# A change to a kernel

A Trainium2 kernel in raw Bass. Each change is traced through the code before it is run; then its result is given, and at the end why.

## The inputs

From the reference program:

~~~python
D_MODEL = 1024
BATCH = 1
SEQ = 256
DEPTH = 1
D_CONV = D_MODEL
CONV_WIDTH = 31
N_HEADS = 8
HEAD_DIM = 64
V_DIM = 2 * HEAD_DIM
ROT_DIM = HEAD_DIM // 4
ROPE_THETA = 500000.0
Q_BLOCK = 128
QK_W = N_HEADS * 2 * HEAD_DIM
V_W = N_HEADS * V_DIM
N_EXPERTS = 32
TOP_K = 4
D_FF = D_MODEL
SWIGLU_ALPHA = 1.702
SWIGLU_LIMIT = 7.0
EPS = 1e-6
IN_COLS = 2 * D_CONV + 2 * QK_W + V_W + 2 * D_MODEL
kernel_name = 'hybrid_conformer_diffattn_moe_block'
_drawn_inputs = setup_inputs
def setup_inputs(seed: int = 0) -> dict:
    key = jax.random.key(seed)
    ks = jax.random.split(key, 32)
    f32 = jnp.float32
    L = DEPTH
    def nrm(k, shape, scale):
        return jax.random.normal(k, shape, f32) * scale
    return {
        'x': nrm(ks[0], (BATCH, SEQ, D_MODEL), 1.0),
        'c': nrm(ks[1], (BATCH, D_MODEL), 1.0),
        'positions': (jnp.arange(SEQ, dtype=jnp.int32)[None, :]
                      + jax.random.randint(ks[2], (BATCH, 1), 0, 1024, dtype=jnp.int32)),
        'w_ada': nrm(ks[3], (L, D_MODEL, 6 * D_MODEL), 0.5 * D_MODEL ** -0.5),
        'b_ada': nrm(ks[4], (L, 6 * D_MODEL), 0.02),
        'norm1_g': 1.0 + nrm(ks[5], (L, D_MODEL), 0.1),
        'w_in': nrm(ks[6], (L, D_MODEL, IN_COLS), D_MODEL ** -0.5),
        'conv_w': nrm(ks[7], (L, CONV_WIDTH, D_CONV), CONV_WIDTH ** -0.5),
        'conv_b': nrm(ks[8], (L, D_CONV), 0.02),
        'conv_ln_g': 1.0 + nrm(ks[9], (L, D_CONV), 0.1),
        'conv_ln_b': nrm(ks[10], (L, D_CONV), 0.02),
        'w_conv_out': nrm(ks[11], (L, D_CONV, D_MODEL), D_CONV ** -0.5),
        'b_conv_out': nrm(ks[12], (L, D_MODEL), 0.02),
        'q_norm_g': 1.0 + nrm(ks[13], (L, HEAD_DIM), 0.1),
        'k_norm_g': 1.0 + nrm(ks[14], (L, HEAD_DIM), 0.1),
        'lambda_q1': nrm(ks[15], (L, HEAD_DIM), 0.1),
        'lambda_k1': nrm(ks[16], (L, HEAD_DIM), 0.1),
        'lambda_q2': nrm(ks[17], (L, HEAD_DIM), 0.1),
        'lambda_k2': nrm(ks[18], (L, HEAD_DIM), 0.1),
        'subln_g': 1.0 + nrm(ks[19], (L, V_DIM), 0.1),
        'w_attn_out': nrm(ks[20], (L, V_W, D_MODEL), V_W ** -0.5),
        'b_gate': nrm(ks[21], (L, 2 * D_MODEL), 0.02),
        'w_o': nrm(ks[22], (L, D_MODEL, D_MODEL), D_MODEL ** -0.5),
        'norm2_g': 1.0 + nrm(ks[23], (L, D_MODEL), 0.1),
        'w_router': nrm(ks[24], (L, D_MODEL, N_EXPERTS), D_MODEL ** -0.5),
        'b_router': nrm(ks[25], (L, N_EXPERTS), 0.01),
        'w_up': nrm(ks[26], (L, N_EXPERTS, D_MODEL, 2 * D_FF), D_MODEL ** -0.5),
        'b_up': nrm(ks[27], (L, N_EXPERTS, 2 * D_FF), 0.02),
        'w_down': nrm(ks[28], (L, N_EXPERTS, D_FF, D_MODEL), D_FF ** -0.5),
        'b_down': nrm(ks[29], (L, N_EXPERTS, D_MODEL), 0.02),
    }
def setup_inputs(seed=0):
    import zlib
    import numpy as np
    out = dict(_drawn_inputs(seed))
    spreads = {}
    factors = {'conv_b': 6.231,
     'conv_ln_g': 3.539,
     'conv_ln_b': 8.0,
     'b_conv_out': 6.887,
     'q_norm_g': 4.637,
     'k_norm_g': 5.349,
     'lambda_q1': 6.327,
     'lambda_k1': 8.0,
     'lambda_q2': 6.476,
     'lambda_k2': 8.0,
     'subln_g': 2.964,
     'b_gate': 8.0,
     'b_router': 4.571,
     'b_up': 8.0,
     'b_down': 8.0}
    for name, (base, spread) in spreads.items():
        noise = np.random.default_rng([zlib.crc32(name.encode()), seed]).standard_normal(out[name].shape)
        drawn = base * np.exp(spread * noise) if base else spread * noise
        out[name] = __import__('jax').numpy.asarray(drawn.astype(out[name].dtype))
    for name, factor in factors.items():
        out[name] = (out[name] * factor).astype(out[name].dtype)
    return out
~~~

## The kernel

This version passes the check below. Parts that the changes do not touch are left out, as marked.

~~~python
import math
from contextlib import ExitStack
import concourse.bass as bass
from concourse import mybir
F32 = mybir.dt.float32
BF16 = mybir.dt.bfloat16
I32 = mybir.dt.int32
U32 = mybir.dt.uint32
ALU = mybir.AluOpType
ACT = mybir.ActivationFunctionType
AX = mybir.AxisListType.X
P = 128
T = 256
TT = T // P
D = 1024
KD = D // P
NB = 512
HEADS = 8
HD = 64
VD = 128
ROT = 16
HALF = ROT // 2
THETA = 500000.0
TAPS = 31
PAD = TAPS - 1
EXPERTS = 32
TOPK = 4
SLOTS = 32
UCOLS = 64
GROUPS = P // SLOTS
CHUNKS = 6
EPS = 1e-6
PARTS = 5
MEAN_AT, VAR_AT = 2, 4
ALPHA = 1.702
LIMIT = 7.0
LAM_INIT = 0.2
SUBLN = 1.0 - LAM_INIT
BLOCKF = KD * NB
RING = 6
NSLOT = 11
GATE_SLOT, VALUE_SLOT, HEAD_SLOT, CONV_SLOT, SMALL_SLOT = 6, 7, 8, 9, 10
SLOT_ORDER = (0, VALUE_SLOT, 1, HEAD_SLOT, 2, 3, CONV_SLOT, GATE_SLOT, 4, 5, SMALL_SLOT)
MASKED = -1e30
ROUTED = 4096.0
TWO_PI = 6.283185307179586
TWO_PI_HI = 6.28125
TWO_PI_MID = 0.0019350051879882812
TWO_PI_LO = 3.0199159819567e-07
ROUND = 12582912.0
PI_F = 3.1415925
def build(nc, x, c, positions, w_ada, b_ada, norm1_g, w_in, conv_w, conv_b, conv_ln_g, conv_ln_b,
# ... lines 53 to 55 left out
    with ctx:
        def sb(name, shape, dt=F32):
            return ctx.enter_context(nc.sbuf_tensor(name, shape, dt))
        def sem(name):
            return ctx.enter_context(nc.semaphore(name))
        W = sb("weights", [P, NSLOT * BLOCKF])
        def slot(i, a=0, b=BLOCKF):
            return W[:, BLOCKF * i + a:BLOCKF * i + b]
        x_tok = sb("x_tok", [P, TT, D])
# ... lines 65 to 67 left out
        ident = sb("ident", [P, P])
# ... lines 69 to 76 left out
        def small(shape, dt=F32):
            nonlocal carved
            size = math.prod(shape[1:])
            width = (size + 1) // 2 if dt == BF16 else size
            flat = W[0:shape[0], BLOCKF * SMALL_SLOT + carved:BLOCKF * SMALL_SLOT + carved + width]
            carved += width
            assert carved <= BLOCKF
            flat = flat if dt == F32 else flat.bitcast(dt)
            if len(shape) == 2:
                return flat
            names = "abc"[:len(shape) - 1]
            return flat.rearrange(f"p ({' '.join(names)}) -> p {' '.join(names)}", **dict(zip(names, shape[1:])))
# ... lines 89 to 108 left out
        area_q = buf_d[:, :, :].rearrange("p a b -> p (a b)")
        area_k = u_conv[:, :, :].rearrange("p a b -> p (a b)")
        Cmb = area_q[:, 0:T]
        xgT = area_q[:, T:2 * T].rearrange("p (r s) -> p r s", r=2)
        act = area_q[:, 512:768]
        actT = area_q[:, 768:1024].rearrange("p (r s) -> p r s", r=2)
        xg = area_q[:, 1024:1280]
        combT = area_q[0:EXPERTS, 512:512 + T]
        rankT = area_q[0:EXPERTS, 768:768 + T // 2].bitcast(BF16)
        ubase = area_q[0:EXPERTS, 896:896 + UCOLS // 2].bitcast(BF16)
        onehot_b = area_q[0:3 * EXPERTS, 928:928 + UCOLS // 2].bitcast(BF16)
        u_end = area_q[0:3 * EXPERTS, 960:960 + UCOLS]
        oe = area_q[:, 1536:2048]
        pick = area_k[:, 0:TT * SLOTS].rearrange("p (t s) -> p t s", t=TT)
        pickw = area_k[:, 64:64 + TT * P].rearrange("p (t s) -> p t s", t=TT)
        junk = area_k[:, 64:64 + NB]
        lgT_sb = area_k[:, 64:64 + T]
        lg = area_k[:, 320:384].rearrange("p (t e) -> p t e", t=TT)
        onehot = area_k[0:3 * EXPERTS, 384:384 + UCOLS]
        place_s = area_k[:, 448:448 + P].rearrange("p (g s) -> p g s", g=GROUPS)
        sel = area_k[0:3 * EXPERTS, 576:576 + SLOTS // 2].bitcast(BF16)
        glu = area_k[:, 592:848]
        comb4 = glu.rearrange("p (k e) -> p k e", e=EXPERTS)
        lin = area_k[:, 848:1104]
        sg = area_k[:, 1104:1360]
        upos = area_k[:, 1360:1488].rearrange("p (t u) -> p t u", t=TT)
        uwt = area_k[:, 1488:1616].rearrange("p (t u) -> p t u", t=TT)
        gate1 = area_k[:, 592:592 + D]
        gate2 = area_k[:, 1616:1616 + NB]
        xg_scale, xg_shift = (area_k[:, 2128 + KD * i:2128 + KD * i + KD].rearrange("p (g r) -> p r g", r=2) for i in range(2))
        rstd2 = area_k[:, 2144:2144 + TT]
        ebias = late[0:3 * EXPERTS, :].bitcast(BF16)
        ebias_f, ebias_r = (slot(HEAD_SLOT, D * i, D * i + D)[0:3 * EXPERTS, :] for i in range(2))
        modrow2 = late[:, 0:2 * NB].rearrange("p (a n) -> p a n", a=2)
        modrow = modrow2[:, 0, :]
# ... lines 144 to 191 left out
        iota_s = small([P, GROUPS, SLOTS])
        tri = small([EXPERTS, 2, 3, EXPERTS], BF16)
        m_col = small([EXPERTS, 2], BF16)
        ecol = small([3 * EXPERTS, 10])
        PS = [ctx.enter_context(nc.psum_tensor(f"bank{i}", [P, NB], F32)) for i in range(8)]
        UP, GX, DOWN, TR = PS[0], PS[1], PS[2], PS[3]
        Y = [[PS[4], PS[5]], [PS[6], PS[7]]]
        blk_full = [sem(f"blk_full{i}") for i in range(RING)]
        w_full = [sem(f"w_full{i}") for i in range(NSLOT)]
        chunk_used = [sem(f"chunk{j}_used") for j in range(CHUNKS)]
        in_c, in_x, in_rows, in_cols, in_small, in_bias, in_moe, in_eb, in_rows2 = (
            sem(n) for n in ("in_c", "in_x", "in_rows", "in_cols", "in_small", "in_bias", "in_moe",
                             "in_eb", "in_rows2"))
# ... lines 205 to 228 left out
        mod_ready, ebias_ready, conv_sum = (sem(n) for n in ("mod_ready", "ebias_ready", "conv_sum"))
        pick_ready, pickw_ready, sel_ready, gathered, xs_ready, xt_done, xm_ready, cmb_ready = (
            sem(n) for n in ("pick_ready", "pickw_ready", "sel_ready", "gathered", "xs_ready", "xt_done", "xm_ready", "cmb_ready"))
        glu_ready, sg_ready, act_ready, t_done, actT_ready, oe_ready, combined = (
            sem(n) for n in ("glu_ready", "sg_ready", "act_ready", "t_done", "actT_ready", "oe_ready", "combined"))
        UP_DONE, DOWN_DONE = chunk_used[3], chunk_used[5]
        out_left, out_right, stored, u_step = sem("out_left"), sem("out_right"), sem("stored"), sem("u_step")
        def block_of(w, col):
            return w[0, :, col:col + NB].rearrange("(k p) n -> p k n", p=P)
        def ada_block(col, i):
            return w_ada[0, :, col:col + 4 * NB].rearrange("(p k) n -> p k n", k=KD)[:, 2 * i:2 * i + 2, :]
        FIRST_ADA, FIRST_CONV = (0, 2, 3, 5), (1, 4)
# ... lines 241 to 260 left out
        SHIFT = (RING - len(blocks)) % RING
        def place(n):
            return (n + SHIFT) % RING
        def blk(n, k=KD):
            return W[:, place(n) * BLOCKF:(place(n) + 1) * BLOCKF].rearrange("p (k n) -> p k n", k=k)
        def first_ada(i, m):
            n, col = FIRST_ADA[i], D * m + T * i
            return (n, blk(n)[:, :, T * m:T * m + T], w_ada[0, :, col:col + T].rearrange("(p k) n -> p k n", k=KD))
        def first_conv(i):
            return blk(FIRST_CONV[i // 2], 8)[:, 4 * (i % 2):4 * (i % 2) + 4, :].rearrange("p (k h) n -> p k h n", h=2)
        def parts_of(n):
            return 0 if n in FIRST_CONV else 2 if n < CONV0 + 4 else 1
        loads_before = [sum(parts_of(m) for m in range(n + 1) if place(m) == place(n)) for n in range(len(blocks))]
        used = {}
        def used_by(n, use):
            used[n] = (bank_full[use % 4], use // 4 + 1)
        def chunk_slot(e, j):
            return (CHUNKS * e + j) % NSLOT
        def chunk_landed(e, j):
            return 16 * ((CHUNKS * e + j) // NSLOT + 1)
        def wslot(e, j):
            return slot(SLOT_ORDER[chunk_slot(e, j)])
        def up_chunk(e, g):
            return wslot(e, g).rearrange("p (r n) -> p r n", r=2)
        def down_chunk(e, h):
            return wslot(e, 4 + h).rearrange("p (g r n) -> p g r n", g=2, r=2)
        def up_group(flat, g):
            return flat.rearrange("p (h c b q) -> p h b c q", h=2, b=2, q=4)[:, g // 2, g % 2, :, :]
# ... lines 289 to 305 left out
        CONV_USE = use_of["conv", 4] - 4
        QK_USE = use_of["qk", 0]
        V_USE = [use_of["v", i] for i in range(4)]
        QKT_USE = use_of["qkT", 0]
        ADA_USE = [use_of["ada", 0], use_of["ada", 1]]
        YC_USE = [use_of["y_conv", i] for i in range(4)]
        OT_USE = use_of["oT", 0]
        YA_USE = use_of["y_attn", 0]
        WO_USE = use_of["w_o", 0]
        M2T_USE = [use_of["mod2T", i] for i in range(2)]
        X1T_USE = [use_of["x1T", i] for i in range(4)]
        LGT_USE, LG_USE, RK_USE, GA_USE, END_USE, CT_USE = (
# ... lines 318 to 320 left out
        MEAN_USE, VAR_USE = use_of["mean", 0], use_of["var", 0]
        def gate_use(h):
            return use_of["gate", h]
        def aT_use(h):
            return use_of["aT", h]
        def o_use(h):
            return use_of["o", h]
# ... lines 328 to 345 left out
        def bank(use):
            return PS[use % 4]
        def conv_bank(k):
            return PS[4 + k] if k < 4 else bank(CONV_USE + k)
        def full(eng, use):
            eng.wait_ge(bank_full[use % 4], use // 4 + 1)
        def freed(eng, use):
            eng.wait_ge(bank_free[use % 4], use // 4 + 1)
        def fill(pe, use):
            if use >= 4:
                pe.wait_ge(bank_free[use % 4], use // 4)
        block = ctx.enter_context(nc.Block())
        @block.sync
        def _(sp):
            sp.dma_start(cT[:], c.rearrange("b (p k) -> p (b k)", k=KD)).then_inc(in_c, 16)
            sp.dma_start(x_tok[:], x[0].rearrange("(t p) d -> p t d", p=P)).then_inc(in_x, 16)
            for i in range(4):
                for m in range(2):
                    n, dst, src = first_ada(i, m)
                    sp.dma_start(dst, src).then_inc(blk_full[place(n)], 16)
                for h in range(2):
                    src = w_in[0, T * i:T * i + T, D * h:D * h + NB].rearrange("(k p) n -> p k n", p=P)
                    sp.dma_start(first_conv(i)[:, :, h, :], src).then_inc(conv_in[i], 16)
                if i == 0:
                    sp.wait_ge(zeroed, 1)
                    for m in range(2):
                        rows = b_ada[0, D * m:D * m + D].rearrange("(i j c) -> j i c", i=4, j=2)
                        dst = ada_bias[64 * m:64 * m + 64:32, 0, :].rearrange("j (i c) -> j i c", i=4)
                        sp.dma_start(dst, rows).then_inc(in_rows, 16)
            for n, src in enumerate(blocks):
                if n < RING:
                    continue
                sp.wait_ge(*used[n - RING])
                dst = blk(n, src.shape[1])
                for half in range(parts_of(n)):
# ... lines 381 to 383 left out
            def load_chunk(e, j):
                if j < 4:
                    src = w_up[0, e, 2 * P * j:2 * P * j + 2 * P, :].rearrange("(p r) n -> p (r n)", r=2)
                    dst = wslot(e, j)
                else:
                    src = w_down[0, e, NB * (j - 4):NB * (j - 4) + NB, :].rearrange("(p r) n -> p (r n)", r=4)
                    dst = wslot(e, j)
                sp.dma_start(dst, src).then_inc(w_full[chunk_slot(e, j)], 16)
            sp.wait_ge(*used[COUT0])
            load_chunk(0, 0)
            full(sp, OT_USE + 3)
            load_chunk(0, 1)
            sp.wait_ge(*used[COUT0 + 1])
            load_chunk(0, 2)
            sp.wait_ge(ebias_ready, 3 * PARTS)
            load_chunk(0, 3)
            for i in range(2):
                sp.wait_ge(*used[AOUT0 + i])
                load_chunk(0, 4 + i)
            full(sp, YA_USE + 3)
            load_chunk(1, 0)
            sp.wait_ge(mixed, 4)
            load_chunk(1, 1)
            for i in range(2):
                sp.wait_ge(*used[WO0 + i])
                load_chunk(1, 2 + i)
            sp.wait_ge(ends_ready, 1)
            sp.wait_ge(units_full, 1)
            load_chunk(1, 4)
            for e in range(EXPERTS - 1):
                end = sp.value_load(unit_ends[0:1, e:e + 1], min_val=e + 1, max_val=UCOLS - 1)
                for j in range(CHUNKS):
                    n = CHUNKS * e + j + NSLOT
                    if n < CHUNKS * EXPERTS:
                        sp.wait_ge(chunk_used[j], end)
                        load_chunk(n // CHUNKS, n % CHUNKS)
            for tt in range(TT):
                sp.wait_ge(out_left, tt + 1)
                sp.dma_start(out[0, tt * P:(tt + 1) * P, 0:NB], x_tok[:, tt, 0:NB]).then_inc(stored, 16)
            sp.wait_ge(stored, 16 * 2 * TT)
        @block.gpsimd
        def _(pool):
            g = nc.gpsimd
            n = 0
            def step(ins):
                nonlocal n
                n += 1
                ins.then_inc(made, 1)
                pool.wait_ge(made, n)
# ... lines 433 to 465 left out
            def part(ins, sem_, n):
                ins.then_inc(sem_, 1)
                pool.wait_ge(sem_, n)
            def parts(dst, src, rest, sem_, n):
                part(g.tensor_copy(dst[0:96, :], src[0:96, :]), sem_, n + 1)
                part(g.tensor_tensor(rest[0:96, :], src[0:96, :], dst[0:96, :], ALU.subtract), sem_, n + 2)
                for q in (1, 2):
                    rows = slice(32 * q, 32 * q + 32)
                    part(g.tensor_copy(dst[rows, :], rest[rows, :]), sem_, n + 2 + q)
                part(g.tensor_tensor(dst[64:96, :], rest[64:96, :], dst[64:96, :], ALU.subtract), sem_, n + PARTS)
# ... lines 476 to 484 left out
            for piece in range(3):
# ... lines 486 to 489 left out
                if piece == 0:
                    pool.wait_ge(swish_ready, KD)
                    for i in range(2):
                        for q in range(4):
                            pool.dma_start(gate1[32 * q:32 * q + 32, NB * i:NB * i + NB],
                                           modrow2[32 * i:32 * i + 32, 0, :]).then_inc(mod_ready, 16)
                        for q in range(2):
                            pool.dma_start(gate2[64 * i + 32 * q:64 * i + 32 * q + 32, :],
                                           modrow2[64 + 32 * i:96 + 32 * i, 1, :]).then_inc(mod_ready, 16)
                    pool.wait_ge(mod_ready, 16 * 12)
                pool.wait_ge(in_eb, 48 * (piece + 1))
                parts(dst, ebias_f, ebias_r, ebias_ready, PARTS * piece)
            pool.wait_ge(h_sq, 4)
            g.tensor_copy(place_s, iota_s).then_inc(place_ready, 1)
            pool.wait_ge(bank_full[LGT_USE % 4], LGT_USE // 4 + 1)
            g.memset(Cmb, 0.0).then_inc(cmb_ready, 1)
            g.memset(oe, 0.0).then_inc(oe_ready, 1)
        MADE = 1 + 1 + 1 + 1 + 2 + 1 + 2 * TT + 2 + 3 + 2 + (1 + 2) + 1 + 1 + HALF + 1
        @block.scalar
        def _(act_e):
            s = nc.scalar
            def load(dst, src, into):
                act_e.dma_start(dst, src).then_inc(into, 16)
# ... lines 513 to 526 left out
            for tt in range(TT):
                s.activation(buf_k[:, tt, :], x_tok[:, tt, :], ACT.Square, accum_out=ssq[:, tt:tt + 1]).then_inc(x_ssq, 1)
            act_e.wait_ge(x_ssq, TT)
            act_e.wait_ge(zeroed, 1)
# ... lines 531 to 542 left out
            def glu_gate(k):
                if k < 4:
                    act_e.wait_ge(lo_full, k + 1)
                else:
                    full(act_e, CONV_USE + k)
                    act_e.wait_ge(lo_free, k - 3)
                s.activation(sg_conv[:, k % 4, :], conv_bank(k)[:, T:2 * T], ACT.Sigmoid).then_inc(glu_sig, 1)
# ... lines 550 to 581 left out
            def keep_aT(h):
                use = aT_use(h)
                full(act_e, use)
                s.copy(aT[:], bank(use)[:, 0:384]).then_inc(bank_free[use % 4], 1)
            def attended(h):
                use = o_use(h)
                full(act_e, use)
                for tt in range(TT):
                    s.activation(qk_junk[:, P * tt:P * tt + P], bank(use)[:, P * tt:P * tt + P], ACT.Square,
                                 accum_out=ssq[:, tt * 8 + h:tt * 8 + h + 1]).then_inc(o_ready, 1)
# ... lines 592 to 632 left out
            def square(tt, half):
                freed(act_e, WO_USE + 2 * tt + half)
                if tt or half:
                    act_e.wait_ge(h_sq, 2 * tt + half)
                s.activation(junk, x_tok[:, tt, NB * half:NB * half + NB], ACT.Square,
                             accum_out=h_ss[:, half, tt:tt + 1]).then_inc(h_sq, 1)
            def keep_x1T(i):
                tt, half = i // 2, i % 2
                full(act_e, X1T_USE[i])
                s.copy(x1T[:, 4 * half:4 * half + 4, P * tt:P * tt + P],
                       bank(X1T_USE[i])[:, :].rearrange("p (k t) -> p k t", k=4)).then_inc(bank_free[X1T_USE[i] % 4], 1)
# ... lines 644 to 654 left out
            full(act_e, LGT_USE)
            s.copy(lgT_sb, bank(LGT_USE)[:, 0:T]).then_inc(bank_free[LGT_USE % 4], 1)
            act_e.wait_ge(lg_ready, 1)
            for tt in range(TT):
# ... lines 659 to 661 left out
            act_e.wait_ge(gathered, 1)
            s.copy(xg, GX[:, 0:T]).then_inc(xs_ready, 1)
            full(act_e, CT_USE)
            s.copy(combT, bank(CT_USE)[0:EXPERTS, 0:T]).then_inc(bank_free[CT_USE % 4], 1)
            act_e.wait_ge(ends_ready, 1)
            count = act_e.value_load(unit_ends[0:1, EXPERTS - 1:EXPERTS], min_val=EXPERTS, max_val=UCOLS - 1)
            with act_e.Fori(0, count) as u:
                act_e.wait_ge(glu_ready, u + 1)
                s.activation(sg, glu, ACT.Sigmoid, scale=ALPHA).then_inc(sg_ready, 1)
                act_e.wait_ge(gathered, u + 2)
                s.copy(xg, GX[:, 0:T]).then_inc(xs_ready, 1)
                act_e.wait_ge(t_done, u + 1)
                s.copy(actT, TR[:, 0:T].rearrange("p (r s) -> p r s", r=2)).then_inc(actT_ready, 1)
                s.copy(Cmb, TR[:, T:2 * T]).then_inc(cmb_ready, 1)
            for tt in range(TT):
                act_e.wait_ge(combined, 2 * tt + 2)
                s.copy(x_tok[:, tt, NB:D], Y[tt][1][:, :]).then_inc(out_right, 1)
                act_e.wait_ge(out_right, tt + 1)
                act_e.dma_start(out[0, tt * P:(tt + 1) * P, NB:D], x_tok[:, tt, NB:D]).then_inc(stored, 16)
        @block.vector
        def _(dve):
            v = nc.vector
            n = 0
            def step(ins):
                nonlocal n
                n += 1
                ins.then_inc(dve_step, 1)
                dve.wait_ge(dve_step, n)
# ... lines 690 to 697 left out
            for tt in range(TT):
                v.tensor_scalar(h1[:, tt, :], x_tok[:, tt, :], rstd[:, tt:tt + 1], None, ALU.mult).then_inc(xn_ready, 1)
            dve.wait_ge(in_rows, 32)
            for i in range(4):
# ... lines 702 to 719 left out
            def ada_row(gi):
                use = ADA_USE[gi]
                dve.wait_ge(in_rows2, 64)
                full(dve, use)
                v.tensor_tensor(modrow2[:, gi, :], bank(use)[:, :], ada_bias[:, 1 + gi, :], ALU.add).then_inc(bank_free[use % 4], 1)
            def glu_tile(k):
                dve.wait_ge(glu_sig, k + 1)
                v.tensor_tensor(u_conv[:, k, PAD:PAD + T], conv_bank(k)[:, 0:T], sg_conv[:, k % 4, :],
                                ALU.mult).then_inc(lo_free if k < 4 else bank_free[(CONV_USE + k) % 4], 1)
            def tap(k, w):
                at = KD * w + k
                return convw[:, at:at + 1]
            def conv(pair, w0, w1):
# ... lines 733 to 740 left out
                for w in range(w0, w1):
                    for k in tiles:
# ... lines 743 to 745 left out
                        else:
                            dve.wait_ge(dve_step, n if w == w0 or (w == TAPS - 1 and k == tiles[1]) else n - 1)
                            ins = v.scalar_tensor_tensor(acc, u_conv[:, k, w:w + T], tap(k, w), acc,
                                                         ALU.mult, ALU.add)
# ... lines 750 to 825 left out
            def columns(gi, first):
                return bank(M2T_USE[gi])[:, :].rearrange("p (h r q z) -> p q h r z", h=2, r=2, q=4)[:, first:first + 2, :, :, 0]
# ... lines 828 to 835 left out
            def keep_o(h):
                use = o_use(h)
                if h == 0:
                    full(dve, QKT_USE + 7)
                dve.wait_ge(o_ready, 2 * h + 2)
                v.tensor_copy(o_tok[:, :, VD * h:VD * h + VD],
                              bank(use)[:, 0:2 * VD].rearrange("p (t e) -> p t e", t=2)).then_inc(bank_free[use % 4], 1)
# ... lines 843 to 916 left out
            def add_branch(tt, half):
                use = WO_USE + 2 * tt + half
                cs = slice(NB * half, NB * half + NB)
                full(dve, use)
                step(v.tensor_tensor(bank(use)[:, :], bank(use)[:, :], gate1[:, cs], ALU.mult))
                v.tensor_tensor(x_tok[:, tt, cs], x_tok[:, tt, cs], bank(use)[:, :], ALU.add).then_inc(bank_free[use % 4], 1)
# ... lines 923 to 969 left out
            v.tensor_copy(m_col[:, 0:1], ecol[e, 1:2]).then_inc(m_ready, 1)
            v.tensor_scalar(rankT, bank(RK_USE)[0:EXPERTS, 0:T], -ROUTED, None, ALU.add).then_inc(bank_free[RK_USE % 4], 1)
            dve.wait_ge(tw_ready, 2 * TT)
            step(v.reciprocal(tsum[:], tsum[:]))
# ... lines 974 to 984 left out
            v.scalar_tensor_tensor(ubase, iota_e[e, :], ecol[e, 4:5], onehot[e, :], ALU.subtract, ALU.mult).then_inc(oh_ready, 1)
            v.tensor_copy(sel, onehot[:, 0:1].to_broadcast([3 * EXPERTS, SLOTS])).then_inc(sel_ready, 1)
            def apply_mod(link, at, done):
                seen = GX[:, T:2 * T].rearrange("p (r g s) -> p r g s", r=2, g=GROUPS)
                to = xgT.rearrange("p r (g s) -> p r g s", g=GROUPS)
                link(v.tensor_tensor(to, seen, xg_scale.unsqueeze(3).to_broadcast([P, 2, GROUPS, SLOTS]), ALU.mult), at)
                v.tensor_tensor(to, to, xg_shift.unsqueeze(3).to_broadcast([P, 2, GROUPS, SLOTS]), ALU.add).then_inc(done, 1)
            dve.wait_ge(xt_done, 1)
            apply_mod(lambda ins, at: step(ins), 0, xm_ready)
# ... lines 994 to 998 left out
            def make_pick(u):
                for tt in range(TT):
                    ins = v.tensor_scalar(pick[:, tt, :], place_s[:, 0, :], upos[:, tt, bass.ds(u, 1)], rstd2[:, tt:tt + 1],
                                          ALU.is_equal, ALU.mult)
                ins.then_inc(pick_ready, 1)
            def make_sel(u):
                v.tensor_copy(sel, onehot[:, bass.ds(u, 1)].to_broadcast([3 * EXPERTS, SLOTS])).then_inc(sel_ready, 1)
            count = dve.value_load(unit_ends[0:1, EXPERTS - 1:EXPERTS], min_val=EXPERTS, max_val=UCOLS - 1)
            PER_UNIT = 3
            with dve.Fori(0, count) as u:
                def link(ins, k):
                    ins.then_inc(u_step, 1)
                    dve.wait_ge(u_step, u * PER_UNIT + k)
# ... lines 1012 to 1019 left out
                pairs = UP[:, :].rearrange("p (f two) -> p f two", two=2)
                v.tensor_scalar(glu, pairs[:, :, 0], LIMIT, None, ALU.min).then_inc(glu_ready, 1)
                link(v.tensor_scalar(lin, pairs[:, :, 1], LIMIT, -LIMIT, ALU.min, ALU.max), 1)
                dve.wait_ge(glu_ready, u + 1)
                link(v.scalar_tensor_tensor(lin, lin, 1.0, glu, ALU.add, ALU.mult), 2)
                dve.wait_ge(sg_ready, u + 1)
                v.tensor_tensor(act, lin, sg, ALU.mult).then_inc(act_ready, 1)
                dve.wait_ge(gathered, u + 2)
                make_sel(u + 1)
                dve.wait_ge(xt_done, u + 2)
                apply_mod(link, 3, xm_ready)
                dve.wait_ge(DOWN_DONE, u + 1)
                v.tensor_tensor(oe, DOWN[:, :], gate2, ALU.mult).then_inc(oe_ready, 1)
            for tt in range(TT):
                dve.wait_ge(combined, 2 * tt + 1)
                v.tensor_copy(x_tok[:, tt, 0:NB], Y[tt][0][:, :]).then_inc(out_left, 1)
        @block.tensor
        def _(pe):
            t = nc.tensor
            def wait_block(n):
                pe.wait_ge(blk_full[place(n)], 16 * loads_before[n])
            def ada_rows(use, n0, i):
                wait_block(n0 + i)
                for k in (2 * i, 2 * i + 1):
                    for gi in range(4):
                        ins = t.matmul(bank(use)[32 * gi:32 * gi + 32, :], c_act[:, k, :], blk(n0 + i, 2)[:, k % 2, NB * gi:NB * gi + NB],
                                       start=(k == 0), stop=(k == KD - 1))
                ins.then_inc(*((ada_done, 1) if i < 3 else (bank_full[use % 4], 1)))
            def mod_row(i):
                if i:
                    pe.wait_ge(mod1_ready, i)
                wait_block(FIRST_ADA[i])
                for k in range(KD):
                    for gi in range(4):
                        ins = t.matmul(PS[0][32 * gi:32 * gi + 32, 0:P], c_act[:, k, :], blk(FIRST_ADA[i])[:, k, P * gi:P * gi + P],
                                       start=(k == 0), stop=(k == KD - 1))
                ins.then_inc(row_done, 1)
            def mod_col(i):
                pe.wait_ge(row_kept, i + 1)
                t.transpose(PS[0][:, P:2 * P], modrow[:, P * i:P * i + P], ident[:]).then_inc(col_done, 1)
            def turn_x(i):
                for odd in range(2):
                    for j in range(2):
                        k = 4 * i + 2 * j + odd
                        for tt in range(TT):
                            ins = t.transpose(PS[2 + odd][:, T * j + P * tt:T * j + P * tt + P], h1[:, tt, P * k:P * k + P], ident[:])
                    ins.then_inc(xT_done, 1)
            def conv_rows(i, tiles):
                for k in tiles:
                    for half in range(2):
                        for kk in range(2):
                            ins = t.matmul(PS[4 + k][:, T * half:T * half + T], first_conv(i)[:, kk, half, P * k:P * k + P],
                                           h1T[:, 2 * i + kk, :], start=False, stop=True,
                                           skip_group_check=True)
                    if i == 3:
                        ins.then_inc(lo_full, 1)
                    elif k == 3:
                        ins.then_inc(quarter_done, 1)
# ... lines 1078 to 1120 left out
            def proj(use, lhsT, tt, n):
                fill(pe, use)
                for k in range(KD):
                    ins = t.matmul(bank(use)[:, :], lhsT[:, k, P * tt:P * tt + P], blk(n)[:, k, :],
                                   start=(k == 0), stop=(k == KD - 1))
                ins.then_inc(bank_full[use % 4], 1)
            def channels(use, n, c, j, rhs):
                at = P * (2 * c + j)
                for k in range(KD):
                    ins = t.matmul(bank(use)[:, T * j:T * j + T], blk(n)[:, k, at:at + P], rhs[:, k, :],
                                   start=(k == 0), stop=(k == KD - 1))
                if j == 1:
                    ins.then_inc(bank_full[use % 4], 1)
# ... lines 1134 to 1143 left out
            def value(i):
                if i % 2 == 0:
                    wait_block(V0 + i // 2)
                proj(V_USE[i], h1T, i % 2, V0 + i // 2)
# ... lines 1148 to 1172 left out
            def turn(h):
                use = aT_use(h)
                fill(pe, use)
                pe.wait_ge(pa_ready, h + 1)
                for k in range(3):
                    ins = t.transpose(bank(use)[:, P * k:P * k + P], pa[:, P * k:P * k + P], ident[:])
                ins.then_inc(bank_full[use % 4], 1)
            def attend(h):
                use = aT_use(h)
                fill(pe, o_use(h))
                pe.wait_ge(bank_free[use % 4], use // 4 + 1)
                vh = v_tok[:, :, VD * h:VD * h + VD]
                use = o_use(h)
                o = bank(use)
                t.matmul(o[:, 0:VD], aT[:, 0:P], vh[:, 0, :], start=True, stop=True)
                t.matmul(o[:, VD:2 * VD], aT[:, P:2 * P], vh[:, 0, :], start=True, stop=False)
                t.matmul(o[:, VD:2 * VD], aT[:, 2 * P:3 * P], vh[:, 1, :], start=False, stop=True).then_inc(
                    bank_full[use % 4], 1)
            pe.wait_ge(lo_free, 4)
            for h in range(HEADS):
# ... lines 1193 to 1213 left out
                if h == MEAN_AT:
                    fill(pe, MEAN_USE)
                    pe.wait_ge(conv_sum, 1)
                    t.matmul(bank(MEAN_USE)[:, 0:T], ones[:], ln_std[:], start=True, stop=True).then_inc(
                        bank_full[MEAN_USE % 4], 1)
                if h == VAR_AT:
                    fill(pe, VAR_USE)
                    pe.wait_ge(conv_sum, 2)
                    t.matmul(bank(VAR_USE)[:, 0:T], ones[:], ln_std[:], start=True, stop=True).then_inc(
                        bank_full[VAR_USE % 4], 1)
            turn(HEADS - 1)
            attend(HEADS - 1)
            def conv_out(i):
                if i % 2 == 0:
                    wait_block(COUT0 + i // 2)
                fill(pe, YC_USE[i])
                for j in range(2):
                    channels(YC_USE[i], COUT0 + i // 2, i % 2, j, conv_acc)
# ... lines 1232 to 1263 left out
            def turn_x1(i):
                use, tt, half = X1T_USE[i], i // 2, i % 2
                fill(pe, use)
                for j in range(4):
                    kk, r = 2 * half + j // 2, j % 2
                    ins = t.transpose(bank(use)[:, P * j:P * j + P],
                                      x_tok[:, tt, T * kk:T * kk + T].rearrange("p (c r) -> p r c", r=2)[:, r, :], ident[:])
                ins.then_inc(bank_full[use % 4], 1)
            def seed(tt, i):
                t.matmul(Y[tt][i][:, :], ident[:], x_tok[:, tt, NB * i:NB * i + NB], start=True, stop=True, skip_group_check=True)
            for i in range(4):
                turn_x1(i)
            seed(0, 0)
            fill(pe, LGT_USE)
            for i in range(4):
                freed(pe, X1T_USE[i])
            pe.wait_ge(ws_ready, 2)
            for r in range(2):
                for g in range(GROUPS):
# ... lines 1283 to 1285 left out
            fill(pe, RK_USE)
            t.matmul(bank(RK_USE)[:, T + EXPERTS:T + 2 * EXPERTS], ones[:], wr_sum[:], start=True, stop=True).then_inc(b2_done, 1)
            fill(pe, LG_USE)
            freed(pe, LGT_USE)
            for tt in range(TT):
                ins = t.matmul(bank(LG_USE)[:, EXPERTS * tt:EXPERTS * tt + EXPERTS], lgT_sb[:, P * tt:P * tt + P], esum[:],
                               start=True, stop=True)
            ins.then_inc(bank_full[LG_USE % 4], 1)
            seed(0, 1)
            freed(pe, LG_USE)
            pe.wait_ge(r0_ready, 1)
            for j in range(TT):
                for tt in range(j + 1):
                    ins = t.matmul(bank(LG_USE)[:, P + j:P + j + 1], upper[:, tt, P * j:P * j + P], routed0[:, tt:tt + 1],
                                   start=(tt == 0), stop=(tt == j))
            ins.then_inc(r0_sum, 1)
            seed(1, 0)
            seed(1, 1)
            pe.wait_ge(routed_ready, 1)
            b = bank(RK_USE)
            for tt in range(TT):
                t.matmul(b[0:EXPERTS, T:T + 1], routed[:, tt, :], ones_b[:, 0:1], start=(tt == 0), stop=(tt == TT - 1))
            for tt in range(TT):
                ins = t.matmul(b[0:EXPERTS, 0:T], routed[:, tt, :], upper[:, tt, :], start=(tt == 0), stop=(tt == TT - 1))
            ins.then_inc(bank_full[RK_USE % 4], 1)
            def gather():
                for tt in range(TT):
                    for g in range(GROUPS):
                        ins = t.matmul(GX[SLOTS * g:SLOTS * g + SLOTS, 0:T], pick[:, tt, :], x_tok[:, tt, T * g:T * g + T],
                                       start=(tt == 0), stop=(tt == TT - 1))
                ins.then_inc(gathered, 1)
            def transpose_halves(bank_, at, src):
                for r in range(2):
                    ins = t.transpose(bank_[:, at + P * r:at + P * r + P], src.rearrange("p (c r) -> p r c", r=2)[:, r, :], ident[:])
                return ins
            def combine(done=None):
                for tt in range(TT):
                    for i in range(2):
                        rows = slice(P // 2 * i, P // 2 * i + P // 2)
                        ins = t.matmul(Y[tt][i][:, :], Cmb[rows, P * tt:P * tt + P], oe[rows, :], start=False, stop=True,
                                       skip_group_check=True)
                        if done is not None:
                            ins.then_inc(done, 1)
            def bias_rows(bank_, groups, rows):
                for g in groups:
                    t.matmul(bank_[SLOTS * g:SLOTS * g + SLOTS, :], sel, rows(g), start=True, stop=False)
            def up_bias(g):
                return up_group(ebias[:, 0:2 * D], g)
            def down_bias(g):
                return ebias[:, 2 * D + NB * (g // 2):2 * D + NB * (g // 2) + NB]
            e = slice(0, EXPERTS)
            fill(pe, GA_USE)
            pe.wait_ge(pick_ready, 1)
            gather()
            pe.wait_ge(m_ready, 1)
            fill(pe, END_USE)
# ... lines 1342 to 1344 left out
            t.matmul(bank(END_USE)[0:1, 32:32 + EXPERTS], m_col[:, 0:1], tri[:, 0, 0, :],
                     start=True, stop=True).then_inc(bank_full[END_USE % 4], 1)
            pe.wait_ge(xs_ready, 1)
            transpose_halves(GX, T, xg).then_inc(xt_done, 1)
# ... lines 1349 to 1365 left out
            ins.then_inc(units_full, 1)
            pe.wait_ge(ebias_ready, 3 * PARTS)
            pe.wait_ge(ends_ready, 1)
            def unit(e, u):
                pe.wait_ge(xm_ready, u + 1)
                pe.wait_ge(sel_ready, u + 1)
                bias_rows(UP, range(GROUPS), up_bias)
                for j in range(4):
                    w = up_chunk(e, j)
                    pe.wait_ge(w_full[chunk_slot(e, j)], chunk_landed(e, j))
                    for r in range(2):
                        for g in range(GROUPS):
                            ins = t.matmul(UP[SLOTS * g:SLOTS * g + SLOTS, :], xgT[:, r, SLOTS * j:SLOTS * j + SLOTS],
                                           up_group(w[:, r, :], g), start=False, stop=(j == 3 and r == 1))
                    ins.then_inc(chunk_used[j], 1)
                pe.wait_ge(oe_ready, u + 1)
                pe.wait_ge(cmb_ready, u + 1)
                combine()
                pe.wait_ge(units_ready, 2)
                bias_rows(DOWN, (0, 2), down_bias)
                pe.wait_ge(pick_ready, u + 2)
                gather()
                pe.wait_ge(pickw_ready, u + 1)
                for tt in range(TT):
                    t.transpose(TR[:, T + P * tt:T + P * tt + P], pickw[:, tt, :], ident[:])
                pe.wait_ge(act_ready, u + 1)
                transpose_halves(TR, 0, act).then_inc(t_done, 1)
                pe.wait_ge(xs_ready, u + 2)
                transpose_halves(GX, T, xg).then_inc(xt_done, 1)
                pe.wait_ge(actT_ready, u + 1)
                for h in range(2):
                    w = down_chunk(e, h)
                    pe.wait_ge(w_full[chunk_slot(e, 4 + h)], chunk_landed(e, 4 + h))
                    for g in range(2):
                        at = SLOTS * (2 * h + g)
                        for i in range(2):
                            for r in range(2):
                                rows = slice(SLOTS * (2 * i + r), SLOTS * (2 * i + r) + SLOTS)
                                ins = t.matmul(DOWN[rows, :], actT[:, r, at:at + SLOTS], w[:, g, r, NB * i:NB * i + NB],
                                               start=(r == 1 and h == 0 and g == 0), stop=(h == 1 and g == 1))
                    ins.then_inc(chunk_used[4 + h], 1)
            begin = 0
            for e in range(EXPERTS):
                end = pe.value_load(unit_ends[0:1, e:e + 1], min_val=e + 1, max_val=UCOLS - 1)
                with pe.Fori(begin, end) as u:
                    unit(e, u)
                begin = end
            pe.wait_ge(xm_ready, begin + 1)
            pe.wait_ge(cmb_ready, begin + 1)
            pe.wait_ge(oe_ready, begin + 1)
            combine(combined)
_INS = ['x', 'c', 'positions', 'w_ada', 'b_ada', 'norm1_g', 'w_in', 'conv_w', 'conv_b', 'conv_ln_g', 'conv_ln_b',
        'w_conv_out', 'b_conv_out', 'q_norm_g', 'k_norm_g', 'lambda_q1', 'lambda_k1', 'lambda_q2', 'lambda_k2',
        'subln_g', 'w_attn_out', 'b_gate', 'w_o', 'norm2_g', 'w_router', 'b_router', 'w_up', 'b_up', 'w_down', 'b_down']
def kernel(**inputs):
# ... lines 1421 to 1425 left out
    for name in _INS:
        a = _np.ascontiguousarray(inputs[name])
        arrays[f"in_{name}"] = a
        args.append(nc.dram_tensor(f"in_{name}", a.shape, mybir.dt.from_np(a.dtype), kind="ExternalInput").ap())
    args.append(nc.dram_tensor("out_0", (1, T, D), F32, kind="ExternalOutput").ap())
# ... lines 1431 to 1434 left out
~~~

## The check

Each version is built for the chip and then run in the instruction-level simulator with its race detector on. The run must end, and the outputs must be finite and agree with the reference within bounds. A version can fail by a data race, a semaphore race, a deadlock, NaN or inf, wrong values, a read of memory that it has not written, or a refusal by the build. The simulator fills memory that was never written with NaN and refuses most reads of bytes that still belong to an earlier tile. The race detector takes semaphore waits and drains, with what follows from them, as order. Queue order serves between TensorE's matmuls and transposes, except in the row-tile case below; on another engine it does not order a compute instruction's write after an earlier compute instruction's read, whatever the distance. It also counts as data races, when nothing orders them, two engines on one PSUM bank and 32-partition quadrant, reads included; two matmuls from different row tiles of one tiling mode into one bank and quadrant; and two Pool instructions in which different Q7 cores both read or both write the same 16 partitions, the cores being counted from each operand's start partition. A wait on an engine's compute instruction covers its earlier compute instructions. Most reads of SBUF or PSUM bytes last written under another tensor's name are refused, padding included.

## Change 1, to the kernel above

~~~diff
--- before.py
+++ after.py
@@ -118,7 +118,7 @@
         ubase = area_q[0:EXPERTS, 896:896 + UCOLS // 2].bitcast(BF16)
         onehot_b = area_q[0:3 * EXPERTS, 928:928 + UCOLS // 2].bitcast(BF16)
         u_end = area_q[0:3 * EXPERTS, 960:960 + UCOLS]
-        oe = area_q[:, 1536:2048]
+        oe = area_q[:, 1536:1536 + T]
         pick = area_k[:, 0:TT * SLOTS].rearrange("p (t s) -> p t s", t=TT)
         pickw = area_k[:, 64:64 + TT * P].rearrange("p (t s) -> p t s", t=TT)
         junk = area_k[:, 64:64 + NB]
@@ -134,7 +134,7 @@
         upos = area_k[:, 1360:1488].rearrange("p (t u) -> p t u", t=TT)
         uwt = area_k[:, 1488:1616].rearrange("p (t u) -> p t u", t=TT)
         gate1 = area_k[:, 592:592 + D]
-        gate2 = area_k[:, 1616:1616 + NB]
+        gate2 = area_k[:, 1616:1616 + T]
         xg_scale, xg_shift = (area_k[:, 2128 + KD * i:2128 + KD * i + KD].rearrange("p (g r) -> p r g", r=2) for i in range(2))
         rstd2 = area_k[:, 2144:2144 + TT]
         ebias = late[0:3 * EXPERTS, :].bitcast(BF16)
@@ -195,7 +195,7 @@
         ecol = small([3 * EXPERTS, 10])
         PS = [ctx.enter_context(nc.psum_tensor(f"bank{i}", [P, NB], F32)) for i in range(8)]
         UP, GX, DOWN, TR = PS[0], PS[1], PS[2], PS[3]
-        Y = [[PS[4], PS[5]], [PS[6], PS[7]]]
+        Y = PS[4:8]
         blk_full = [sem(f"blk_full{i}") for i in range(RING)]
         w_full = [sem(f"w_full{i}") for i in range(NSLOT)]
         chunk_used = [sem(f"chunk{j}_used") for j in range(CHUNKS)]
@@ -354,6 +354,8 @@
         def fill(pe, use):
             if use >= 4:
                 pe.wait_ge(bank_free[use % 4], use // 4)
+        def out_quarter(q):
+            return out[0, :, T * q:T * q + T].rearrange("(t p) n -> p t n", p=P)
         block = ctx.enter_context(nc.Block())
         @block.sync
         def _(sp):
@@ -417,9 +419,9 @@
                     if n < CHUNKS * EXPERTS:
                         sp.wait_ge(chunk_used[j], end)
                         load_chunk(n // CHUNKS, n % CHUNKS)
-            for tt in range(TT):
-                sp.wait_ge(out_left, tt + 1)
-                sp.dma_start(out[0, tt * P:(tt + 1) * P, 0:NB], x_tok[:, tt, 0:NB]).then_inc(stored, 16)
+            for q in (0, 1):
+                sp.wait_ge(out_left, q + 1)
+                sp.dma_start(out_quarter(q), x_tok[:, :, T * q:T * q + T]).then_inc(stored, 16)
             sp.wait_ge(stored, 16 * 2 * TT)
         @block.gpsimd
         def _(pool):
@@ -495,7 +497,7 @@
                                            modrow2[32 * i:32 * i + 32, 0, :]).then_inc(mod_ready, 16)
                         for q in range(2):
                             pool.dma_start(gate2[64 * i + 32 * q:64 * i + 32 * q + 32, :],
-                                           modrow2[64 + 32 * i:96 + 32 * i, 1, :]).then_inc(mod_ready, 16)
+                                           modrow2[64 + 32 * i:96 + 32 * i, 1, T * q:T * q + T]).then_inc(mod_ready, 16)
                     pool.wait_ge(mod_ready, 16 * 12)
                 pool.wait_ge(in_eb, 48 * (piece + 1))
                 parts(dst, ebias_f, ebias_r, ebias_ready, PARTS * piece)
@@ -673,11 +675,11 @@
                 act_e.wait_ge(t_done, u + 1)
                 s.copy(actT, TR[:, 0:T].rearrange("p (r s) -> p r s", r=2)).then_inc(actT_ready, 1)
                 s.copy(Cmb, TR[:, T:2 * T]).then_inc(cmb_ready, 1)
-            for tt in range(TT):
-                act_e.wait_ge(combined, 2 * tt + 2)
-                s.copy(x_tok[:, tt, NB:D], Y[tt][1][:, :]).then_inc(out_right, 1)
-                act_e.wait_ge(out_right, tt + 1)
-                act_e.dma_start(out[0, tt * P:(tt + 1) * P, NB:D], x_tok[:, tt, NB:D]).then_inc(stored, 16)
+            for q in (2, 3):
+                act_e.wait_ge(combined, q + 1)
+                s.copy(x_tok[:, :, T * q:T * q + T], Y[q].rearrange("p (t n) -> p t n", t=TT)).then_inc(out_right, 1)
+                act_e.wait_ge(out_right, q - 1)
+                act_e.dma_start(out_quarter(q), x_tok[:, :, T * q:T * q + T]).then_inc(stored, 16)
         @block.vector
         def _(dve):
             v = nc.vector
@@ -1029,10 +1031,10 @@
                 dve.wait_ge(xt_done, u + 2)
                 apply_mod(link, 3, xm_ready)
                 dve.wait_ge(DOWN_DONE, u + 1)
-                v.tensor_tensor(oe, DOWN[:, :], gate2, ALU.mult).then_inc(oe_ready, 1)
-            for tt in range(TT):
-                dve.wait_ge(combined, 2 * tt + 1)
-                v.tensor_copy(x_tok[:, tt, 0:NB], Y[tt][0][:, :]).then_inc(out_left, 1)
+                v.tensor_tensor(oe, DOWN[:, 0:T], gate2, ALU.mult).then_inc(oe_ready, 1)
+            for q in (0, 1):
+                dve.wait_ge(combined, q + 1)
+                v.tensor_copy(x_tok[:, :, T * q:T * q + T], Y[q].rearrange("p (t n) -> p t n", t=TT)).then_inc(out_left, 1)
         @block.tensor
         def _(pe):
             t = nc.tensor
@@ -1269,11 +1271,12 @@
                     ins = t.transpose(bank(use)[:, P * j:P * j + P],
                                       x_tok[:, tt, T * kk:T * kk + T].rearrange("p (c r) -> p r c", r=2)[:, r, :], ident[:])
                 ins.then_inc(bank_full[use % 4], 1)
-            def seed(tt, i):
-                t.matmul(Y[tt][i][:, :], ident[:], x_tok[:, tt, NB * i:NB * i + NB], start=True, stop=True, skip_group_check=True)
+            def seed(q):
+                t.matmul(Y[q].rearrange("p (t n) -> p t n", t=TT), ident[:], x_tok[:, :, T * q:T * q + T], start=True, stop=True,
+                         skip_group_check=True)
             for i in range(4):
                 turn_x1(i)
-            seed(0, 0)
+            seed(0)
             fill(pe, LGT_USE)
             for i in range(4):
                 freed(pe, X1T_USE[i])
@@ -1291,7 +1294,7 @@
                 ins = t.matmul(bank(LG_USE)[:, EXPERTS * tt:EXPERTS * tt + EXPERTS], lgT_sb[:, P * tt:P * tt + P], esum[:],
                                start=True, stop=True)
             ins.then_inc(bank_full[LG_USE % 4], 1)
-            seed(0, 1)
+            seed(1)
             freed(pe, LG_USE)
             pe.wait_ge(r0_ready, 1)
             for j in range(TT):
@@ -1299,8 +1302,8 @@
                     ins = t.matmul(bank(LG_USE)[:, P + j:P + j + 1], upper[:, tt, P * j:P * j + P], routed0[:, tt:tt + 1],
                                    start=(tt == 0), stop=(tt == j))
             ins.then_inc(r0_sum, 1)
-            seed(1, 0)
-            seed(1, 1)
+            seed(2)
+            seed(3)
             pe.wait_ge(routed_ready, 1)
             b = bank(RK_USE)
             for tt in range(TT):
@@ -1320,19 +1323,19 @@
                 return ins
             def combine(done=None):
                 for tt in range(TT):
-                    for i in range(2):
-                        rows = slice(P // 2 * i, P // 2 * i + P // 2)
-                        ins = t.matmul(Y[tt][i][:, :], Cmb[rows, P * tt:P * tt + P], oe[rows, :], start=False, stop=True,
-                                       skip_group_check=True)
-                        if done is not None:
+                    for q in range(GROUPS):
+                        rows = slice(SLOTS * q, SLOTS * q + SLOTS)
+                        ins = t.matmul(Y[q][:, T * tt:T * tt + T], Cmb[rows, P * tt:P * tt + P], oe[rows, :], start=False,
+                                       stop=True, skip_group_check=True)
+                        if done is not None and tt == TT - 1:
                             ins.then_inc(done, 1)
-            def bias_rows(bank_, groups, rows):
-                for g in groups:
-                    t.matmul(bank_[SLOTS * g:SLOTS * g + SLOTS, :], sel, rows(g), start=True, stop=False)
+            def bias_rows(bank_, width, rows):
+                for g in range(GROUPS):
+                    t.matmul(bank_[SLOTS * g:SLOTS * g + SLOTS, 0:width], sel, rows(g), start=True, stop=False)
             def up_bias(g):
                 return up_group(ebias[:, 0:2 * D], g)
             def down_bias(g):
-                return ebias[:, 2 * D + NB * (g // 2):2 * D + NB * (g // 2) + NB]
+                return ebias[:, 2 * D + T * g:2 * D + T * g + T]
             e = slice(0, EXPERTS)
             fill(pe, GA_USE)
             pe.wait_ge(pick_ready, 1)
@@ -1369,7 +1372,7 @@
             def unit(e, u):
                 pe.wait_ge(xm_ready, u + 1)
                 pe.wait_ge(sel_ready, u + 1)
-                bias_rows(UP, range(GROUPS), up_bias)
+                bias_rows(UP, NB, up_bias)
                 for j in range(4):
                     w = up_chunk(e, j)
                     pe.wait_ge(w_full[chunk_slot(e, j)], chunk_landed(e, j))
@@ -1382,7 +1385,7 @@
                 pe.wait_ge(cmb_ready, u + 1)
                 combine()
                 pe.wait_ge(units_ready, 2)
-                bias_rows(DOWN, (0, 2), down_bias)
+                bias_rows(DOWN, T, down_bias)
                 pe.wait_ge(pick_ready, u + 2)
                 gather()
                 pe.wait_ge(pickw_ready, u + 1)
@@ -1398,11 +1401,11 @@
                     pe.wait_ge(w_full[chunk_slot(e, 4 + h)], chunk_landed(e, 4 + h))
                     for g in range(2):
                         at = SLOTS * (2 * h + g)
-                        for i in range(2):
-                            for r in range(2):
-                                rows = slice(SLOTS * (2 * i + r), SLOTS * (2 * i + r) + SLOTS)
-                                ins = t.matmul(DOWN[rows, :], actT[:, r, at:at + SLOTS], w[:, g, r, NB * i:NB * i + NB],
-                                               start=(r == 1 and h == 0 and g == 0), stop=(h == 1 and g == 1))
+                        for r in range(2):
+                            for q in range(GROUPS):
+                                rows = slice(SLOTS * q, SLOTS * q + SLOTS)
+                                ins = t.matmul(DOWN[rows, 0:T], actT[:, r, at:at + SLOTS], w[:, g, r, T * q:T * q + T],
+                                               start=False, stop=(h == 1 and g == 1 and r == 1))
                     ins.then_inc(chunk_used[4 + h], 1)
             begin = 0
             for e in range(EXPERTS):
~~~

### Trace

1. The hunks in order.
 - `oe` and `gate2` shrink from 512 to 256 columns (area_q 1536:1792, area_k 1616:1872).
 - `Y` becomes the flat list of banks 4 to 7.
 - `out_quarter(q)` is a new DRAM view.
 - SP stores quarters 0 and 1 on `out_left`, `stored`.
 - Pool loads `gate2` per quarter on `mod_ready`.
 - ACT evacuates quarters 2 and 3 on `out_right`, `stored`.
 - DVE makes `oe` from `DOWN[:, 0:T]` and evacuates quarters 0 and 1.
 - `seed(q)` fills one bank with both token tiles.
 - `combine` uses four 32-row slices, and `combined` increments only at tt=1.
 - `bias_rows` takes a width, and `down_bias` a quarter.
 - The DOWN matmuls put column quarter q on rows 32q, with every r in one quadrant.

2. `gate2`. Rows 64i+32q receive `modrow2[64 + 32 * i:96 + 32 * i, 1, T * q:T * q + T]`. Modulation row group 2+i holds columns 512i to 512i+511, as the old half-wide copy used it. For i=0: rows 0:32 get columns 0:256 and rows 32:64 get 256:512. For i=1: rows 64:96 get 512:768 and rows 96:128 get 768:1024. Rows 32Q therefore hold quarter Q. There are 4+2 DMAs per i, 12 in all, matching `pool.wait_ge(mod_ready, 16 * 12)`. All 128 rows by 256 columns are written before use.

3. The DOWN sum. The weight view is `(g r n)` per chunk h, with n=1024, so `T * q:T * q + T` ends at 1024 for q=3. Each quadrant receives (h,g,r) in all eight combinations, against `actT[:, r, at:at + SLOTS]` with at = 0, 32, 64, 96 for 2h+g. The pairing of weight and activation is the old one. Previously r=0 and r=1 went to separate quadrants and combine added them over 64 rows; here PSUM adds them and combine contracts 32 rows. The total is the same.

4. Are the accumulation flags still right, now that `start=(r == 1 ...)` is gone? `bias_rows(DOWN, T, down_bias)` runs over all four groups with `start=True`. By the Trainium skill on PSUM, that clears the bank's bits for the quadrant written and sets them on the written columns. The first down matmul of quadrant q, `start=False`, finds bits set on columns 0:256 and adds. The next unit's bias clears again. Each quadrant has one opening and a stop at h=1, g=1, r=1, which is its last matmul. Rows 32 and 96, which used to open themselves, now open through the bias.

5. Bias operands. `ebias[:, 2 * D + T * g:...]` spans 2048 to 3071 for g=0..3, the same range as the two old halves. Contraction is over 96 partitions, output is [32, 256]. For UP, width NB gives `0:512`, equal to the old `:`. Each quadrant gets one full bias for its own columns, where formerly quadrants 0 and 2 got it for their half; it is counted once. `pe.wait_ge(ebias_ready, 3 * PARTS)` precedes every unit.

6. Hazards around the two extra bias matmuls. They read `sel`; DVE rewrites it in `make_sel(u + 1)` after `dve.wait_ge(gathered, u + 2)`. `gathered` is incremented by gather's last matmul, issued after `bias_rows(DOWN, ...)`, so the wait covers them. They write DOWN, which DVE read for unit u-1's `oe`; `pe.wait_ge(oe_ready, u + 1)` stands earlier in the unit. At u=0 the value 1 is the memset; at u=1 the value 2 needs unit 0's multiply. That closes both.

7. `combine` and row tiles. Operands are `Cmb[rows, ...]` and `oe[rows, :]` at partitions 0, 32, 64, 96, 32 rows each, which are legal row positions. Can two row tiles of one mode meet in one bank and quadrant? Output is `Y[q][:, T * tt:T * tt + T]`: tile q writes bank 4+q only, for tt=0 and tt=1 alike. Four tiles, four banks. The seed also writes bank 4+q, but with 128 contraction rows, so it is a full-array matmul in another tiling mode. No conflict follows.

8. Combine values. `seed(q)` writes `Y[q]` viewed [128, 2, 256] from `x_tok[:, :, T*q:T*q+T]`: 512 columns, exactly one bank, with every bit set. Later `start=False` matmuls add at columns 256tt, matching the seeded layout. Cmb's rows: the old code used rows 64i to 64i+63 against two 32-slot partials of the same slots, both needing the full weight, and `pickw` has 128 = 4×32 columns per token tile. So rows 32q+s carry slot s in each group. Moving rows 32q+s of `oe` hold quarter q. Correct.

9. Do the seeds read x_tok early? `seed(0)` now reads tt=1 as well. All four `turn_x1(i)` precede it on PE, and i=2 and i=3 read tt=1, columns 0:1024. Whatever ordered those reads after `add_branch` lies earlier on the same queue; part of it is left out. The reads of banks 4 to 7 in `glu_tile` are covered by `pe.wait_ge(lo_free, 4)`, which stands before the head loop.

10. `oe` reuse. DVE writes `oe` after `dve.wait_ge(DOWN_DONE, u + 1)`, incremented by the final down matmul (h=1, g=1, r=1, q=3), which comes after the unit's combine. `Cmb` is overwritten after `t_done`, also after combine. The memset of `oe` covers the new 256 columns before unit 0. One PSUM and one SBUF input to the DVE multiply is legal.

11. Final drain. `combined` rises at tt=1 for q=0,1,2,3, to 1..4. DVE waits 1 and 2; ACT waits 3 and 4. By the TensorE page of the Trainium skill, matmuls complete in program order, so value q+1 means both tt parts of `Y[q]` are in. While DVE reads bank 4, PE may write banks 5 to 7: disjoint. DVE's q=0 copy now overwrites x_tok tt=1 columns already at `combined` 1; the last x_tok reader is a gather, issued before this combine, so it is covered.

12. Stores. SP waits `out_left` 1, 2. ACT waits `out_right` q-1 = 1, 2. Source and destination are both [128, 2, 256]; the four quarters cover 256×1024. Four increments of 16 make 64, and `sp.wait_ge(stored, 16 * 2 * TT)` is 64. No wait lost its increment.

13. New expression: `Y[q].rearrange(...)` is called on the PSUM tensor itself, where other printed lines first index `[:, :]`. Reshaping a tensor directly is a documented form. The result is [128, 2, 256] for PE output and for ACT and DVE input, equal in shape to its partner operand.

14. Weighing. Values, flags, row tiles, counters and lifetimes all close. The riskiest new access is the four-row-tile combine into Y, closed by `Y[q][:, T * tt:T * tt + T]`, which gives each row tile its own bank. A small doubt remains about the direct reshape of a PSUM tensor. The forecast is a pass.

Verdict before the run: it passes the check (chance of passing: 86 in 100).

### Result

The version passed the check. It also gave the right result on a Trainium2 chip.

## Why change 1 passed

A near version failed with a data race:

~~~text
PsumBankConflict: PSUM bank conflict (core 0): PE WRITE(bank4) and the earlier PE WRITE(bank4) both use PSUM bank 4, partitions 0-31, and nothing orders them: the earlier instruction is PE instruction #1014 and engine PE is only synchronized with PE instructions through #972. PSUM collision: two Tensor Engine matmuls from different row tiles (stationary operands at SBUF partitions 0 and 32, tiling mode 32x128) write the same PSUM bank quadrant (partitions 0-127 and 0-127) without ordering. The PE array runs different row tiles of one tiling mode concurrently; on trn2 this is NRT error 1004 (PSUM_COLLISION) at 4 or more fp32 columns per matmul and silently wrong sums at 1-2 columns.
[cut]
~~~

From that version to this one (the hunks that bear on the fault; 6 others are left out):

~~~diff
--- before.py
+++ after.py
@@ -196,5 +196,5 @@
         PS = [ctx.enter_context(nc.psum_tensor(f"bank{i}", [P, NB], F32)) for i in range(8)]
         UP, GX, DOWN, TR = PS[0], PS[1], PS[2], PS[3]
-        Y = [[PS[4], PS[5]], [PS[6], PS[7]]]
+        Y = PS[4:8]
         blk_full = [sem(f"blk_full{i}") for i in range(RING)]
         w_full = [sem(f"w_full{i}") for i in range(NSLOT)]
@@ -1270,9 +1272,10 @@
                                       x_tok[:, tt, T * kk:T * kk + T].rearrange("p (c r) -> p r c", r=2)[:, r, :], ident[:])
                 ins.then_inc(bank_full[use % 4], 1)
-            def seed(tt, i):
-                t.matmul(Y[tt][i][:, :], ident[:], x_tok[:, tt, NB * i:NB * i + NB], start=True, stop=True, skip_group_check=True)
+            def seed(q):
+                t.matmul(Y[q].rearrange("p (t n) -> p t n", t=TT), ident[:], x_tok[:, :, T * q:T * q + T], start=True, stop=True,
+                         skip_group_check=True)
             for i in range(4):
                 turn_x1(i)
-            seed(0, 0)
+            seed(0)
             fill(pe, LGT_USE)
             for i in range(4):
@@ -1320,14 +1323,11 @@
                 return ins
             def combine(done=None):
-                for odd in range(2):
-                    for tt in range(TT):
-                        for i in range(2):
-                            q = 2 * i + (odd + tt) % 2
-                            rows = slice(SLOTS * q, SLOTS * q + SLOTS)
-                            cols_q = slice(T * (q % 2), T * (q % 2) + T)
-                            ins = t.matmul(Y[tt][i][:, cols_q], Cmb[rows, P * tt:P * tt + P], oe[rows, :], start=False, stop=True,
-                                           skip_group_check=True)
-                            if done is not None and odd == 1:
-                                ins.then_inc(done, 1)
+                for tt in range(TT):
+                    for q in range(GROUPS):
+                        rows = slice(SLOTS * q, SLOTS * q + SLOTS)
+                        ins = t.matmul(Y[q][:, T * tt:T * tt + T], Cmb[rows, P * tt:P * tt + P], oe[rows, :], start=False,
+                                       stop=True, skip_group_check=True)
+                        if done is not None and tt == TT - 1:
+                            ins.then_inc(done, 1)
             def bias_rows(bank_, width, rows):
                 for g in range(GROUPS):
~~~

The easiest place to break was `combine`, which now contracts in four 32-row slices, so four row tiles issue matmuls side by side into PSUM. TensorE queue order does not serve between writes into one bank and quadrant from different row tiles of one tiling mode, which the array runs concurrently. The PSUM page of the Trainium skill says two TensorE writes from different row tiles of one tiling mode into one bank and quadrant collide, with wrong sums or error 1004.

What keeps it right is `Y[q][:, T * tt:T * tt + T]` with `Y = PS[4:8]`. Row tile q, at rows 0, 32, 64 or 96, writes bank 4+q for both token tiles and never another.

The near version kept `Y[tt][i]` and took `q = 2 * i + (odd + tt) % 2`. For tt=0, i=0 that gives q=0 when odd=0 and q=1 when odd=1: bank 4 from SBUF partitions 0 and 32, the pair of row tiles the message names, with mode 32x128. Its `cols_q` separated the columns and its `odd` loop put three matmuls between the two. Neither is an order, and disjoint columns still share the bank and quadrant.

`seed(q)` and the stores follow the new layout, bank by column quarter. The version also gave the right result on a chip.

The trace in hindsight. The forecast was right. Step 7 decided it: q alone selects the bank, so tt=0 and tt=1 of tile q meet only in bank 4+q. Steps 3, 4, 8 and 11 recount correctly: eight adds per quadrant on top of one bias, a 512-column seed per bank, `combined` reaching 4 with `Y[q]` whole at q+1. The pass settles the doubt of step 13 about `Y[q].rearrange`. Step 9 rested partly on left-out lines for the order after `add_branch`, and step 2 on the old copy for which modulation columns `ada_row` leaves in `modrow2`, since the block list and the calls are left out.

To carry over. When a contraction is split into 32-row tiles that accumulate in PSUM, list the bank and quadrant each row tile writes: no two row tiles of one tiling mode may share one without a wait or an explicit drain, whatever their columns or distance in the queue.
